# A change to a kernel

A Trainium2 kernel in Tile. Each change is traced through the code before it is run; then its result is given, and at the end why.

## The inputs

From the reference program:

~~~python
D_MODEL = 1024
BATCH = 1
SEQ = 256
DEPTH = 1
N_META = 16
BLOCK = 128
PAD_FRONT = BLOCK - N_META
N_HEADS = 8
QK_NOPE = 64
QK_ROPE = 32
V_DIM = 64
Q_LORA = 256
KV_LORA = 128
ROPE_THETA = 10000.0
ATTN_SCALE = (QK_NOPE + QK_ROPE) ** -0.5
ATTN_WIDTH = N_HEADS * V_DIM
CONV_DIM = 512
CONV_GROUPS = 8
CONV_W = 3
MIX_WIDTH = ATTN_WIDTH + CONV_DIM
IN_COLS = Q_LORA + KV_LORA + QK_ROPE + 3 * CONV_DIM
SPLITS = [Q_LORA, Q_LORA + KV_LORA, Q_LORA + KV_LORA + QK_ROPE,
          Q_LORA + KV_LORA + QK_ROPE + CONV_DIM, Q_LORA + KV_LORA + QK_ROPE + 2 * CONV_DIM]
N_GROUPS = 4
EXPERTS_PER_GROUP = 8
N_EXPERTS = N_GROUPS * EXPERTS_PER_GROUP
TOP_K = 2
D_FF = 256
EPS = 1e-6
NEG_INF = -1e30
LRU_WIDTH = D_MODEL
LRU_BLOCKS = 16
LRU_BLOCK_W = LRU_WIDTH // LRU_BLOCKS
LRU_C = 8.0
CONV_W_2 = 4
ATT_HEADS = 16
ATT_HEAD_DIM = 64
ATT_WIDTH = ATT_HEADS * ATT_HEAD_DIM
Q_BLOCK = 128
D_FF_2 = 4 * D_MODEL
PLE_DIM = 256
NORM_EPS = 1e-6
IN_WIDTH = sum(IN_SPLITS)
def setup_inputs(seed=0):
    out = dict(first_inputs(seed))
    for name, value in second_inputs(seed + 1).items():
        if name != "x":
            out[name + "_2"] = value
    return out
def setup_inputs(seed=0):
    import zlib
    import numpy as np
    out = dict(_drawn_inputs(seed))
    spreads = {}
    factors = {'b_group_router': 4.257,
     'b_expert_router': 2.755,
     'norm_mix_g_2': 7.537,
     'conv_b_2': 3.743,
     'b_rgate_2': 31.076,
     'b_igate_2': 23.48,
     'norm_mlp_g_2': 16.132,
     'norm_ple_g_2': 200.0,
     'norm_final_g_2': 22.251,
     'p_2': 8.426,
     'w_ple_gate_2': 18.304,
     'w_ple_2': 8.485}
    for name, (base, spread) in spreads.items():
        noise = np.random.default_rng([zlib.crc32(name.encode()), seed]).standard_normal(out[name].shape)
        drawn = base * np.exp(spread * noise) if base else spread * noise
        out[name] = __import__('jax').numpy.asarray(drawn.astype(out[name].dtype))
    for name, factor in factors.items():
        out[name] = (out[name] * factor).astype(out[name].dtype)
    return out
~~~

## The kernel

This version passes the check below. Parts that the changes do not touch are left out, as marked.

~~~python
from contextlib import ExitStack
from itertools import chain as chain_iter, zip_longest
import concourse.bass as bass
import concourse.tile as tile
from concourse import mybir
F32 = mybir.dt.float32
F32R = mybir.dt.float32r
BF16 = mybir.dt.bfloat16
I32 = mybir.dt.int32
ACTF = mybir.ActivationFunctionType
ALU = mybir.AluOpType
AX = mybir.AxisListType
# ... lines 13 to 15 left out
T = 256
# ... lines 17 to 20 left out
NE = 128 // C
NG = 32 // NE
def body(tc, I, out):
# ... lines 24 to 28 left out
    small = ctx.enter_context(tc.tile_pool(name="small", bufs=4))
    w_a = ctx.enter_context(tc.tile_pool(name="w_a", bufs=5))
    psum = ctx.enter_context(tc.tile_pool(name="psum", bufs=8, space=PSUM))
    def bank(name="ps"):
        return psum.tile([128, 512], F32, tag="ps", name=name)
# ... lines 34 to 75 left out
    def rsqrt_steps(ms, eng=dve):
        p, n = ms.shape
        t = small.tile([p, 4 * n], F32, tag=f"rs{p}_{n}", name="rs")
# ... lines 79 to 103 left out
    def rsqrt(ms, eng=dve):
        y, steps = rsqrt_steps(ms, eng)
        for _ in steps:
            pass
        return y
    def gain():
        r = []
        for hf in range(2):
# ... lines 112 to 115 left out
            r.append(ps)
        return r
    class Weights:
# ... lines 119 to 125 left out
        def add(self, src, pattern=None, **kw):
# ... lines 127 to 129 left out
            self.todo.append(split)
# ... lines 131 to 140 left out
        def half(self, ap):
            w = self.slot().rearrange("p (c f) -> p c f", c=4)
            nc.sync.dma_start(w, ap.rearrange("(c p) f -> p c f", p=128))
            for c in range(2):
                self.add(w[:, 2 * c:2 * c + 2, :], "p (c f) -> p c f", c=2)
        def split(self):
            t = self.hlpool.tile([128, 2, 1024], F32R, tag="hl", name="hl", bufs=3)
            hl, los = self.todo.pop(0)([t[:, 0, :], t[:, 1, :]])
            self.done.append(hl)
# ... lines 150 to 154 left out
        def next(self, flush=True):
            while self.todo and len(self.done) <= self.ahead:
                self.split()
            if flush:
                self.flush()
            return self.done.pop(0)
# ... lines 161 to 164 left out
    class Late:
        def __init__(self):
            self.q = []
        def add(self, f, delay=1):
            self.q.append((delay, f))
        def step(self):
            q, self.q = self.q, []
            for d, f in q:
                if d > 1:
                    self.q.append((d - 1, f))
                    continue
                g = f() if callable(f) else f
                if g is not None and next(g, self) is not self:
                    self.q.append((1, g))
# ... lines 179 to 181 left out
    def copy_hi(hi, lo, src, g=None, eng=dve):
        if g is None:
            act.copy(hi, src)
# ... lines 185 to 193 left out
    def phase1(pk, pe_, pq, pc, ph, pa, pools, w_g, w_i):
# ... lines 195 to 236 left out
        def conv_tiles(hf):
            tiles = []
            for c0 in (928, 1440, 416):
# ... lines 240 to 242 left out
                tiles.append(w)
# ... lines 244 to 256 left out
        W.todo.append(split_ukv)
# ... lines 258 to 267 left out
        for c in range(2):
            W.todo.append(lambda hl, c=c: split_uq(hl, c))
# ... lines 270 to 290 left out
        def vectors(row, n, dst):
            ps = bank("vT")
            pe.transpose(ps[:, 0:n], row, ident[0:n, 0:n])
            act.copy(dst, ps[:, 0:n])
# ... lines 295 to 306 left out
        for j in (0, 2, 1):
# ... lines 308 to 310 left out
            if j == 0:
                pe.transpose(pst[7][:, 288:296], grow, ident[0:8, 0:8])
                act.copy(gT, pst[7][:, 288:296])
# ... lines 314 to 336 left out
        def proj(w, t0, n, ps, rows=False):
            mm24(ps, lambda k, c: w[k][:, c, :], lambda k, c: hnT[k][:, c, t0:t0 + n], rows)
        class TokenSums:
            def __init__(self, n, last, toks, beside=None):
                self.n, self.last, self.toks, self.beside = n, last, toks, beside
# ... lines 342 to 345 left out
            def sum(self, j):
                if j == 0:
                    self.ps = self.beside.ps[:, 4:8] if self.beside else bank("psn")
                for k, (t0, w) in enumerate(self.toks):
                    pe.matmul(self.ps[0:w, k:k + 1], lhsT=self.sq[j][:, t0:t0 + w], rhs=ones_n[self.n],
                              start=j == 0 and k == 0 and not self.beside, stop=j == self.last, skip_group_check=True)
# ... lines 352 to 383 left out
        def piece(t0, n, ps):
            w = W.next(False)
# ... lines 386 to 419 left out
        def fill(n=1):
            for _ in range(n):
                next(filler, None)
        nkv, nq = TokenSums(128, 0, TOKS), TokenSums(256, 1, ((0, 128), (128, 128)))
        pckv = bank("pckv")[:, 0:TP]
        proj(W.next(), 0, TP, pckv, True)
# ... lines 426 to 431 left out
        proj(W.next(), 0, TP, pkpe)
# ... lines 433 to 436 left out
        for j in range(2):
            pcq = bank("pcq")[:, 0:T]
            proj(W.next(), NM, T, pcq)
# ... lines 440 to 450 left out
        act.copy(kr, pkpe[0:64, :])
        dve.tensor_tensor(kr, kr, rbT[0:64, :], op=ALU.mult)
        fill()
        for i in range(2):
            act.copy(xres[:, i, :].rearrange("t (c p) -> t c p", c=8), xn[:, i, :].rearrange("t (p c) -> t c p", c=8))
# ... lines 456 to 466 left out
        act.copy(fb, fbp)
# ... lines 468 to 474 left out
        ukv = W.next()
        pool.tensor_copy(kT[64:96, 6:8, :], t1.unsqueeze(1).to_broadcast([32, 2, TP]))
        for j in range(4):
            ps = bank("pk")[:, 0:TP]
            mm3(ps, [u[:, 128 * j:128 * j + 128] for u in ukv], ckv, True, True)
            for k in range(2):
                hs = slice(64 * k, 64 * k + 64)
                dve.tensor_tensor(kT[0:64, 2 * j + k, :], ps[hs, :], fb[hs, :], op=ALU.mult)
# ... lines 483 to 487 left out
        for j, (_, n) in enumerate(TOKS):
# ... lines 489 to 496 left out
        uq = [W.next(), W.next()]
# ... lines 498 to 506 left out
        for j in range(2):
# ... lines 508 to 512 left out
            for h in range(4):
                hs = slice(32 * h, 32 * h + 32)
                (pool if h % 2 else dve).tensor_tensor(qT[64:96, 4 * j + h, :], q1[hs, :], q2[hs, :], op=ALU.add)
            for i in range(2):
                ps = uqmm(128 * (2 * j + i))
                act.copy(qT[0:64, 4 * j + 2 * i, :], ps[0:64, :])
                act.copy(qT[0:64, 4 * j + 2 * i + 1, :], ps[64:128, :])
# ... lines 520 to 523 left out
        def scores(h):
# ... lines 525 to 527 left out
            for i in range(2):
# ... lines 529 to 532 left out
                sc.append(ps)
# ... lines 534 to 548 left out
        def turn(h):
# ... lines 550 to 557 left out
            act.copy(pta, p1[:, 0:384])
            act.copy(ptm, p2[0:16, 0:T])
            pts[h] = pta, ptm
        def values(h):
# ... lines 562 to 574 left out
            if h % 2 == 1:
                j = h // 2
                los.append(copy_hi(mrg[1][:, 0, j, :], mrg[1][:, 1, j, :], pso[0][:, 0:T], vT[:, 19 + j:20 + j]))
# ... lines 578 to 587 left out
        def out_mm(half, n, w, ps, i, hf):
            mm3(ps[i][hf], [mrg[half][:, k, n, 128 * i:128 * i + 128] for k in range(2)],
# ... lines 590 to 598 left out
        for n in range(4):
            w = W.next()
# ... lines 601 to 610 left out
        for n in range(2):
            w = W.next()
# ... lines 613 to 638 left out
        def evacuate(i, hf):
            cs = hsl[hf]
            dve.scalar_tensor_tensor(mix[:, i, cs], pm[i][hf], fa[:, i:i + 1], mix[:, i, cs], op0=ALU.mult, op1=ALU.add)
            act.activation(pm[i][hf], mix[:, i, cs], ACTF.Square, scale=1.0 / 32, accum_out=ss[:, i, hf:hf + 1])
            pool.tensor_tensor(my[:, i, :].rearrange("t (c p) -> t p c", c=8)[:, 64 * hf:64 * hf + 64, :],
                               mix[:, i, cs].rearrange("t (p c) -> t p c", c=8),
                               gpost[:, cs].rearrange("t (p c) -> t p c", c=8), op=ALU.mult)
        def add_mixed(i):
            for hf, cs in enumerate(hsl):
                dve.scalar_tensor_tensor(xres[:, i, cs], my[:, i, cs], ys[i], xres[:, i, cs], op0=ALU.mult, op1=ALU.add)
                act.activation(mix[:, i, cs], xres[:, i, cs], ACTF.Square, scale=1.0 / 32, accum_out=ss2[:, i, hf:hf + 1])
                yield
        chains = [chain(0), chain(1)]
        def token_chunk(i, c):
            return hn2T[:, c, 128 * i:128 * i + 128], xps[i][c // 4][:, 128 * (c % 4):128 * (c % 4) + 128], gfT[:, c:c + 1]
        def factor():
            m = small.tile([128, 2], F32, tag="mr", name="mr", bufs=1)
            dve.tensor_tensor(m, ss2[:, :, 0], ss2[:, :, 1], op=ALU.add)
            y, g = rsqrt_steps(m)
            yield y
            for _ in g:
                yield y
        w = [W.next(), W.next()]
        lgp = bank("lgp")[:, 0:72].rearrange("p (i e) -> p i e", i=2)
        for i in range(2):
            for hf in range(2):
                for n in range(2):
                    out_mm(1, 2 + n, w[n], pm, i, hf)
                if i and hf:
                    for _ in range(4):
                        next(chains[0])
                evacuate(i, hf)
        for i in range(2):
            xps[i] = [bank("xps") for _ in range(2)]
            to_features(xps, xres, i, ident, True)
        mixed = chain_iter(add_mixed(0), add_mixed(1))
        for _ in chains[0]:
            next(chains[1], None)
        next(mixed)
        for _ in chains[1]:
            pass
        to_features(xps, my, 0, dg[0], False)
        to_features(xps, my, 1, dg[1], False)
        for _ in mixed:
            pass
        times_gain(hn2T[:, 0:4, 0:128], xps[0][0], 0)
        for i, c in [(0, 4), (0, 5), (0, 6), (0, 7), (1, 0), (1, 1), (1, 2), (1, 3)]:
            d, p, g = token_chunk(i, c)
            act.activation(d, p, ACTF.Copy, scale=g)
        for _ in range(12):
            pe.matmul(lgp.rearrange("p i e -> p (i e)")[:, 0:64], lhsT=identb, rhs=identb[:, 0:64], start=True, stop=True)
        for k, r in enumerate(factor()):
            if k in (1, 3, 5, 7):
                d, p, g = token_chunk(1, 4 + k // 2)
                dve.tensor_scalar(d, p, g, None, op0=ALU.mult)
        for i in range(2):
            for c in range(8):
                pe.matmul(lgp[:, i, :], lhsT=hn2T[:, c, 128 * i:128 * i + 128], rhs=rw[:, c, :],
                          start=c == 0, stop=c == 7)
        return hn2T, lgp, r
    def moe(px, pools, hn2T, lgp, r, w_b):
        W = Weights(pools, None)
        def xcol(ps, b, i):
            return ps[b % 4][:, 256 * (b // 4) + 128 * i:256 * (b // 4) + 128 * i + 128]
        def half(name, dt=F32):
            return px.tile([128, 512], dt, tag="half", name=name, bufs=1)
        def load_up(aps, cuts=(0, 8)):
            ws = [W.slot().rearrange("p (c f) -> p c f", c=8) for _ in aps]
            for a, b in zip(cuts, cuts[1:]):
                for w, ap in zip(ws, aps):
                    nc.sync.dma_start(w[:, a:b, :], ap.rearrange("(p c) f -> p c f", c=8)[:, a:b, :])
            return ws
        def load_down(aps, cuts=(0, D)):
            ws = [W.slot().rearrange("p (c f) -> p c f", c=2) for _ in aps]
            for a, b in zip(cuts, cuts[1:]):
                for w, ap in zip(ws, aps):
                    nc.sync.dma_start(w[:, :, a:b], ap.rearrange("(p c) f -> p c f", c=2)[:, :, a:b])
            return ws
        parts = (0, 512, 768, D)
        def load_group(g):
            cut = ((0, 4, 8), parts) if g == NG - 1 else ((0, 8), (0, D))
            ap = [[I[nm][0, NE * g + j] for j in range(NE)] for nm in ("w_gate", "w_up", "w_down")]
            if g == 0:
                *gate, shg, shu, last = load_up(ap[0][:-1] + [I["w_sh_gate"][0], I["w_sh_up"][0]] + ap[0][-1:])
                return (shg, shu), ([gate + [last], load_up(ap[1])], load_down(ap[2]))
            return [load_up(ap[0]), load_up(ap[1], cut[0])], load_down(ap[2], cut[1])
        (shg, shu), g0 = load_group(0)
        groups = [g0]
# ... lines 727 to 733 stand in the diff
                pe.matmul(psh[k][j], lhsT=(shg, shu)[k][:, c, 128 * j:128 * j + 128], rhs=hn2T[:, c, :],
                          start=c == 0, stop=c == 7)
        shared_up(0, 0)
        def st(n, name):
            return px.tile([128, 2, n], F32, tag=f"st{n}", name=name, bufs=6)
        def by_group(a):
            return a.rearrange("p i (g e) -> p i g e", g=4)
        temps = half("temps")
        lg = temps[:, 0:72].rearrange("p (i e) -> p i e", i=2)
        for i in range(2):
            dve.scalar_tensor_tensor(lg[:, i, :], lgp[:, i, :], r[:, i:i + 1], rb, op0=ALU.mult, op1=ALU.add)
        def first_max(val, m, eq, k, oh):
            sh = list(val.shape)
            def bc(a):
                return a.unsqueeze(len(sh) - 1).to_broadcast(sh)
            rmp = ramp[:, 0:sh[-1]].unsqueeze(1)
            if len(sh) == 4:
                rmp = rmp.unsqueeze(1)
            dve.reduce_max(m, val, axis=AX.X)
            yield
            dve.tensor_tensor(eq, val, bc(m), op=ALU.is_equal)
            yield
            dve.tensor_tensor(eq, eq, rmp.to_broadcast(sh), op=ALU.mult)
            yield
            dve.reduce_max(k, eq, axis=AX.X)
            yield
            dve.tensor_tensor(oh, eq, bc(k), op=ALU.is_equal)
            yield
        el = by_group(lg[:, :, 4:36])
        m1, m2, kx = [st(4, nm) for nm in ("m1", "m2", "kx")]
        el2, eq, oh1, oh2 = [temps[:, 72 + 64 * k:136 + 64 * k].rearrange("p (i e) -> p i e", i=2) for k in range(4)]
        gm, gk, geq, ge, ohg = px.tile([128, 2], F32, name="gm"), px.tile([128, 2], F32, name="gk"), st(4, "geq"), \
            st(4, "ge"), st(4, "ohg")
        def experts():
            yield from first_max(el, m1, by_group(eq), kx, by_group(oh1))
            dve.scalar_tensor_tensor(by_group(el2), by_group(oh1), NEG, el, op0=ALU.mult, op1=ALU.add)
            yield
            yield from first_max(by_group(el2), m2, by_group(eq), kx, by_group(oh2))
            dve.tensor_tensor(eq, oh1, oh2, op=ALU.add)
            yield
        def best_group():
            gv = lg[:, :, 0:4]
            yield from first_max(gv, gm, geq, gk, ohg)
            dve.tensor_tensor(ge, gv, gm.unsqueeze(2).to_broadcast([128, 2, 4]), op=ALU.subtract)
            act.activation(ge, ge, ACTF.Exp)
            yield
        for _ in zip_longest(experts(), best_group()):
            pass
        og = ohg.unsqueeze(3).to_broadcast([128, 2, 4, 8])
        ohb = px.tile([128, 2, 32], BF16, name="ohb")
        dve.tensor_tensor(by_group(ohb), by_group(eq), og, op=ALU.mult)
        rkp = bank("rkp")[:, 0:64].rearrange("p (i e) -> p i e", i=2)
        pe.matmul(rkp[:, 0, :], lhsT=ltb, rhs=ohb[:, 0, :], start=True, stop=True)
        pe.matmul(rkp[:, 1, :], lhsT=onesb, rhs=ohb[:, 0, :], start=True, stop=False)
        pe.matmul(rkp[:, 1, :], lhsT=ltb, rhs=ohb[:, 1, :], start=False, stop=True)
        e2 = px.tile([128, 2], F32, name="e2")
        dve.tensor_tensor(m2, m2, m1, op=ALU.subtract)
        act.activation(m2, m2, ACTF.Exp)
        rk = px.tile([128, 2, 32], F32, name="rk")
        dve.scalar_tensor_tensor(rk, rkp, 1.0, ohb, op0=ALU.add, op1=ALU.mult)
        def dispatch(g):
            S = px.tile([128, 2, 128], F32, tag="S", name="S", bufs=1)
            es = slice(NE * g, NE * g + NE)
            dve.tensor_tensor(S.rearrange("p i (e c) -> p i e c", e=NE),
                              rk[:, :, es].unsqueeze(3).to_broadcast([128, 2, NE, C]),
                              slot1.unsqueeze(1).unsqueeze(1).to_broadcast([128, 2, NE, C]), op=ALU.is_equal)
            return S
        def gather(S):
            xg = px.tile([128, 8, 128], F32, tag="xg", name="xg", bufs=1)
            for hf in range(2):
                ps = bank("xgp")
# ... lines 805 to 815 stand in the diff
        dve.reciprocal(gw, gw)
        dve.tensor_tensor(m2, m2, ohg, op=ALU.mult)
        dve.reduce_sum(e2, m2, axis=AX.X)
        dve.tensor_scalar(w1, e2, 1.0, None, op0=ALU.add)
        dve.reciprocal(w1, w1)
        dve.tensor_tensor(w1, w1, gw, op=ALU.mult)
        dve.tensor_tensor(e2, w1, e2, op=ALU.mult)
        cw = px.tile([128, 2, 32], F32, name="cw")
        for a, b in ((oh1, w1), (oh2, e2)):
            dve.tensor_tensor(a, a, b.unsqueeze(2).to_broadcast([128, 2, 32]), op=ALU.mult)
        dve.tensor_tensor(oh1, oh1, oh2, op=ALU.add)
        dve.tensor_tensor(by_group(cw), by_group(oh1), og, op=ALU.mult)
        cwo = px.tile([128, 2, 32], F32, name="cwo")
        dve.scalar_tensor_tensor(cwo, rk, float(C), cw, op0=ALU.is_gt, op1=ALU.mult)
        for i in range(2):
            dve.tensor_scalar(cwo[:, i, :], cwo[:, i, :], r[:, i:i + 1], None, op0=ALU.mult)
        def slots(S):
            ps = bank("stp")
            for i in range(2):
                pe.transpose(ps[:, 128 * i:128 * i + 128], S[:, i, :], ident)
            for i in range(2):
                pe.matmul(ps[:, 256:256 + NE], lhsT=S[:, i, :], rhs=cw[:, i, NE * g:NE * g + NE],
                          start=i == 0, stop=i == 1)
            for i in range(2):
                pe.matmul(ps[:, 256 + NE:257 + NE], lhsT=S[:, i, :], rhs=r[:, i:i + 1], start=i == 0, stop=i == 1)
            ST = px.tile([128, T], F32 if g < NG - 1 else F32R, tag="ST", name="ST", bufs=1)
            act.copy(ST, ps[:, 0:T])
            cs = small.tile([128, NE + 2], F32, tag="cws", name="cws")
            dve.tensor_tensor(cs[:, 0:NE], ps[:, 256:256 + NE], qmask, op=ALU.mult)
            dve.reduce_sum(cs[:, NE:NE + 1], cs[:, 0:NE], axis=AX.X)
            rs = cs[:, NE + 1:NE + 2]
            dve.tensor_copy(rs, ps[:, 256 + NE:257 + NE])
            dve.tensor_tensor(cs[:, NE:NE + 1], cs[:, NE:NE + 1], rs, op=ALU.mult)
            return ST, cs[:, NE:NE + 1], rs
        def gemm1(ws, xg, ps, c0=0, c1=8):
            for c in range(c0, c1):
                for j in range(NE):
                    pe.matmul(ps[C * j:C * j + C, :], lhsT=xg[:, c, C * j:C * j + C],
                              rhs=ws[j][:, c, :], start=c == 0, stop=c == 7, tile_position=(0, C * j))
        xps = []
        def x_features(k):
            xps.append(bank("xT"))
# ... lines 858 to 867 stand in the diff
                pe.transpose(ps[:, c, :], hv[:, c, :], ident)
            hidT = px.tile([128, 2, 128], F32, tag="hidT", name="hidT", bufs=1)
            act.copy(hidT, ps)
            return hidT
        def gemm2(wd, hidT, a, b):
            ps = bank("py")[:, 0:b - a]
            cs = slice(a, b)
            for c in range(2):
                for j in range(NE):
                    pe.matmul(ps[C * j:C * j + C, :], lhsT=hidT[:, c, C * j:C * j + C], rhs=wd[j][:, c, cs],
                              start=c == 0, stop=c == 1, tile_position=(0, C * j))
            return ps
        def acc(i, a, b):
            return yacc[i][a // 512][:, a % 512:a % 512 + b - a]
        def scatter(ST, y, a, b):
            for k, part in enumerate(y):
                for i in range(2):
                    pe.matmul(acc(i, a, b), lhsT=ST[:, 128 * i:128 * i + 128], rhs=part, start=False,
                              stop=k == len(y) - 1, skip_group_check=True)
        def shared_rest():
            shared_up(0, 1, 2)
            ps = bank("rsb")[:, 0:T]
            for i in range(2):
                pe.matmul(ps[:, 128 * i:128 * i + 128], lhsT=r[:, i:i + 1].to_broadcast([128, 128]), rhs=ident,
                          start=True, stop=True)
            rT = px.tile([128, T], F32, tag="S", name="rT", bufs=1)
            act.copy(rT, ps)
            for j in range(2):
                shared_up(1, j)
            hs = half("hs").rearrange("p (c t) -> p c t", c=2)
            for j in range(2):
                dve.tensor_tensor(hs[:, j, :], psh[0][j], rT, op=ALU.mult)
                act.activation(hs[:, j, :], hs[:, j, :], ACTF.Silu)
                dve.tensor_tensor(hs[:, j, :], hs[:, j, :], rT, op=ALU.mult)
                dve.tensor_tensor(hs[:, j, :], hs[:, j, :], psh[1][j], op=ALU.mult)
            return hs
        def shared_down(hs):
            for i in range(2):
                for hf in range(2):
                    for c in range(2):
                        pe.matmul(yacc[i][hf], lhsT=hs[:, c, 128 * i:128 * i + 128],
                                  rhs=shd[:, c, 512 * hf:512 * hf + 512], start=c == 0, stop=c == 1)
        def decay():
            lt = px.tile([128, 8, 8], F32, tag="hidT", name="lt", bufs=1)
            lam = vT2[:, 56:64]
            la, th, n_, d_, e_, s_, s2, pl = [lt[:, k, :] for k in range(8)]
            act.activation(la, lam, ACTF.Abs)
            act.activation(th, la, ACTF.Tanh, scale=1.0 / 32)
            dve.tensor_scalar(n_, th, -1.0, 1.0, op0=ALU.mult, op1=ALU.add)
            dve.tensor_scalar(d_, th, 1.0, None, op0=ALU.add)
            dve.reciprocal(d_, d_)
            dve.tensor_tensor(e_, n_, d_, op=ALU.mult)
            for _ in range(4):
                dve.tensor_tensor(e_, e_, e_, op=ALU.mult)
            dve.tensor_scalar(s_, e_, 2.0, None, op0=ALU.add)
            dve.reciprocal(s_, s_)
            dve.tensor_tensor(s_, s_, e_, op=ALU.mult)
            dve.tensor_tensor(s2, s_, s_, op=ALU.mult)
            dve.memset(pl, 1.0 / 15)
            for k in (13, 11, 9, 7, 5, 3, 1):
                dve.tensor_tensor(pl, pl, s2, op=ALU.mult)
                dve.tensor_scalar(pl, pl, 1.0 / k, None, op0=ALU.add)
            dve.tensor_tensor(pl, pl, s_, op=ALU.mult)
            dve.tensor_scalar(la, lam, -1.0, 0.0, op0=ALU.mult, op1=ALU.max)
            dve.scalar_tensor_tensor(la, pl, 2.0, la, op0=ALU.mult, op1=ALU.add)
            dve.tensor_scalar(cpl[:, 0, :], la, -8.0, None, op0=ALU.mult)
            dve.tensor_scalar(cpl[:, 1, :], la, 4.0, None, op0=ALU.mult)
        rmi = px.tile([1, 1], I32, name="rmi")
        def most():
            rmx = px.tile([128, 1], F32, name="rmx")
            dve.reduce_max(rmx, rk, axis=AX.XY)
            ps = bank("rmxp")
            pe.transpose(ps[0:1, 0:128], rmx, ident)
            dve.reduce_max(rmi, ps[0:1, 0:128], axis=AX.X)
        def beyond():
            n_max = nc.values_load(rmi, min_val=0, max_val=T)
            with tc.If(n_max > C):
                with tc.For_i(0, 32, 1) as e:
                    hb = half("hb").rearrange("p (f i t) -> p f i t", f=2, i=2)
                    for fh in range(2):
                        hid = px.tile([128, 256], F32, tag="S", name="hid", bufs=1)
                        for k, nm in enumerate(("w_gate", "w_up")):
                            w = px.tile([128, 8, 128], F32, tag="xg", name="bw", bufs=1)
                            nc.sync.dma_start(w, I[nm][0][bass.ds(e, 1)].rearrange(
                                "e (p c) f -> (e p) c f", c=8)[:, :, 128 * fh:128 * fh + 128])
                            for i in range(2):
                                po = bank("bps")[:, 0:128]
                                for c0 in range(0, 8, 2):
                                    ps = bank("bhc")[:, 0:256]
                                    for c in range(2):
                                        pe.transpose(ps[:, 128 * c:128 * c + 128], hv[i][:, c0 + c, :], ident)
                                    hc = px.tile([128, 2, 128], F32, tag="hidT", name="hc", bufs=1)
                                    times_gain(hc, ps, c0)
                                    for c in range(2):
                                        pe.matmul(po, lhsT=hc[:, c, :], rhs=w[:, c0 + c, :],
                                                  start=c0 + c == 0, stop=c0 + c == 7)
                                hi = hid[:, 128 * i:128 * i + 128]
                                if k == 0:
                                    act.activation(hi, po, ACTF.Silu, scale=r[:, i:i + 1])
                                else:
                                    dve.scalar_tensor_tensor(hi, po, cwo[:, i, 0:1], hi, op0=ALU.mult, op1=ALU.mult)
                        for i in range(2):
                            ps = bank("bht")[:, 0:128]
                            pe.transpose(ps, hid[:, 128 * i:128 * i + 128], ident)
                            act.copy(hb[:, fh, i, :], ps)
                    for fh in range(2):
                        w = px.tile([128, D], F32, tag="xg", name="bw", bufs=1)
                        nc.sync.dma_start(w, I["w_down"][0][bass.ds(e, 1), 128 * fh:128 * fh + 128, :].rearrange(
                            "e p f -> (e p) f"))
                        for i in range(2):
                            for hf in range(2):
                                pe.matmul(yacc[i][hf], lhsT=hb[:, fh, i, :], rhs=w[:, 512 * hf:512 * hf + 512],
                                          start=False, stop=fh == 1, skip_group_check=True)
# ... lines 981 to 994 stand in the diff
                gps = gain()
                sl = W.slot()
                gpf, sqs = sl[:, 0:D], sl[:, D:2 * D]
                for hf in range(2):
# ... lines 999 to 1007 stand in the diff
                x_features(0)
                gemm1(up[1], xg, pu, 4)
                x_features(1)
# ... lines 1011 to 1031 stand in the diff
        cuts = list(zip(parts, parts[1:]))
        def gained(k, i):
            a, b = cuts[k]
            dve.tensor_tensor(hn[:, i, a:b], acc(i, a, b), gpf[:, a:b], op=ALU.mult)
        def finish(k, ps):
            a, b = cuts[k]
            cs = slice(a, b)
            y = [half("yhi", F32R)[:, 0:b - a], ylo[:, 0:b - a]]
            copy2(*y, ps)
            scatter(ST, y, a, b)
            for i in range(2):
# ... lines 1043 to 1052 stand in the diff
        dg = px.tile([128, 128], F32, tag="S", name="dg", bufs=1)
        ys, steps = [], []
        for i in (1, 0):
            m = small.tile([128, 1], F32, tag="st", name="st")
            dve.reduce_sum(m, ss[:, i, :], axis=AX.X)
            y_, k = rsqrt_steps(m)
            ys.append(y_)
            steps.append(k)
            for _ in range(2 + i):
                next(k)
        for _ in steps[0]:
            next(steps[1], None)
        dve.tensor_scalar(dg, ident, ys[0], None, op0=ALU.mult)
        for _ in steps[1]:
            pass
        hv, xv = [a.rearrange("t (h f) -> t h f", h=2) for a in (hn[:, 0, :], xnat[:, 0, :])]
        for c in range(2):
            gained(2, 1 - c)
            cs = slice(256 * c, 256 * c + 256)
            dve.scalar_tensor_tensor(hv[:, :, cs], hv[:, :, cs], ys[1], xv[:, :, cs], op0=ALU.mult, op1=ALU.add)
        for b in (0, 4, 1, 5, 2, 6, 3, 7):
            pe.matmul(xcol(xps, b, 1), lhsT=hn[:, 1, 128 * b:128 * b + 128], rhs=dg,
                      start=False, stop=b >= 4, skip_group_check=True)
        for b in (0, 4, 1, 5, 2, 6, 3, 7):
            pe.transpose(xcol(xps, b, 0), hn[:, 0, 128 * b:128 * b + 128], ident)
        return xps
    def block2(px, xps):
        W = Weights([w_a], px)
        w_in = I["w_in_2"][0]
        def sect(k):
            return w_in[:, 1024 * k:1024 * k + 1024]
        def all_cols(ap):
            for t in range(ap.shape[1] // 256):
                W.cols(ap[:, 256 * t:256 * t + 256])
        all_cols(sect(0))
        gates = [px.tile([128, 8, 128], F32, name=f"gate{k}") for k in range(2)]
        pt = px.tile([128, 2, 256], F32, name="pt")
        maskT = px.tile([128, 128], BF16, name="maskT")
        negtri = px.tile([128, 128], F32R, name="negtri")
        negone = px.tile([128, 128], F32R, name="negone")
        def h4(name, dt=F32):
            return px.tile([128, 4, T], dt, tag="h4", name=name, bufs=20)
        def sm(name):
            return px.tile([128, T], F32, tag="sm", name=name, bufs=8)
        class Big:
            def __init__(self, name, dt=F32, now=True):
                self.name, self.dt, self.t = name, dt, {}
                if now:
                    self.half(0), self.half(1)
            def half(self, k):
                if k not in self.t:
                    self.t[k] = h4(self.name, self.dt)
                return self.t[k]
            def __call__(self, c):
                return self.half(c // 4)[:, c % 4, :]
        vT = vT2
        xT = xres.rearrange("p i (c t) -> p (i c) t", t=T)
        def acc4(name):
            t = [bank(name) for _ in range(4)]
            return lambda b: t[b % 4][:, T * (b // 4):T * (b // 4) + T]
        class Norm:
            def __init__(self):
                self.t = []
            def square(self, src, t=None, keep=False):
                sq = sm("sq") if t is None else t
                act.activation(sq, src, ACTF.Square)
                if keep or not self.t:
                    self.t.append(sq)
                else:
                    pool.tensor_tensor(self.t[0], self.t[0], sq, op=ALU.add)
            def sum(self):
                self.ps = bank("st")
                sq = [a for t in self.t for a in ([t] if len(t.shape) == 2 else [t[:, k, :] for k in range(2)])]
                for k, a in enumerate(sq):
                    for i in range(2):
                        pe.matmul(self.ps[:, i:i + 1], lhsT=a[:, 128 * i:128 * i + 128], rhs=ones_n[D],
# ... lines 1129 to 1131 left out
            def spread(self):
# ... lines 1133 to 1137 left out
                act.copy(self.rT, ps)
        late = Late()
        def piece():
            w = W.next(False)
# ... lines 1142 to 1144 left out
        def blocks(x, fn, fill=None, delay=()):
            for b in range(8):
# ... lines 1147 to 1149 left out
                if fill is not None:
                    next(fill, None)
# ... lines 1152 to 1169 left out
        for hf in range(2):
            for kh in range(2):
                W.half(w_in[512 * kh:512 * kh + 512, 4096 + 512 * hf:4096 + 512 * hf + 512])
# ... lines 1173 to 1217 left out
        next(mixed)
# ... lines 1219 to 1231 left out
        def recurrence():
            for hf in range(2):
                rt, it, a0, tt = [h4(f"lru{k}") for k in range(4)]
                for w, dst, bias in ((gates[0], rt, 40), (gates[1], it, 48)):
                    for b in range(4):
                        ps = bank("pg")[:, 0:T]
# ... lines 1238 to 1274 left out
        for hf in range(2):
            pv = [bank("pv2") for _ in range(2)]
            for n in range(4):
# ... lines 1278 to 1282 left out
                next(rec, None)
# ... lines 1284 to 1287 left out
        for _ in rec:
            pass
# ... lines 1290 to 1294 left out
        half = [slice(64 * e, 64 * e + 64) for e in range(2)]
        def att_z(b):
            z = [bank("z") for _ in range(2)]
            for e, hs in enumerate(half):
                pe.matmul(z[e][:, 0:256], lhsT=kT(b)[hs, 0:128], rhs=qT(b)[hs, :], start=True, stop=False, **mm)
            for e, hs in enumerate(half):
                pe.matmul(z[e][:, 256:384], lhsT=kT(b)[hs, 128:256], rhs=qT(b)[hs, 128:256], start=False, stop=False, **mm)
# ... lines 1302 to 1305 left out
            for e in range(2):
# ... lines 1307 to 1315 left out
                sp.append((hi, lo))
            zs[b], sps[b] = z, sp
        def att_sum(b):
            z, sp = zs.pop(b), sps.pop(b)
            ats[b] = []
            for e in range(2):
# ... lines 1322 to 1326 left out
                at = px.tile([128, 384], F32, tag="at", name="at", bufs=4)
                act.activation(at, z[e][:, 0:384], ACTF.Exp)
                ats[b].append(at)
        def att_v(b):
            at = ats.pop(b)
            po = bank("po2")[:, 0:T]
            for i in range(2):
                for e, hs in enumerate(half):
                    vs = slice(128 * (b % 4) + 64 * e, 128 * (b % 4) + 64 * e + 64)
                    pe.matmul(po[hs, 128 * i:256], lhsT=v[b // 4][:, i, vs], rhs=at[e][:, 256 * i:256 + 128 * i],
# ... lines 1337 to 1356 left out
        next(att)
# ... lines 1358 to 1360 left out
        def att_and_yl():
            for k in range(8):
                next(att)
                if k in (4, 6):
                    j = k // 2 - 2
                    copy2(ylh[0].half(j), ylh[1].half(j), yl.t[j])
                yield
        blocks(hT, scaled(sa), att_and_yl())
        next(att)
# ... lines 1370 to 1382 left out
        for _ in att:
            pass
# ... lines 1385 to 1388 left out
        w = [W.next(), W.next()]
        W.ahead = 2
        for b in range(8):
# ... lines 1392 to 1395 left out
            act.copy(pw(b), ps)
# ... lines 1397 to 1408 left out
        def down(b, u, w, first, last):
            pa_ = acc(b)
            mm3(pa_, [a[:, 128 * b:128 * b + 128] for a in w], u, first and b < 4, last and b >= 4, True)
# ... lines 1412 to 1441 left out
        w = [W.next()]
        W.eng = pool
        w.append(W.next())
# ... lines 1445 to 1458 left out
        xg = {}
# ... lines 1460 to 1470 left out
        def turn(b):
            for i in range(2):
                if b % 4 == 0:
                    fin[i][b // 4] = bank("fin")
                pe.transpose(fin[i][b // 4][:, 128 * (b % 4):128 * (b % 4) + 128], xg[b][:, 128 * i:128 * i + 128],
                             ident)
        def f_ple(b, ps):
# ... lines 1478 to 1485 left out
            xg[b] = g
# ... lines 1487 to 1492 left out
        for _ in tail:
            pass
        ov = out[0].rearrange("(a p) d -> p a d", p=128)
        for hf in range(2):
# ... lines 1497 to 1549 left out
~~~

## The check

Each version is built for the chip and then run in the instruction-level simulator with its race detector on. The run must end, and the outputs must be finite and agree with the reference within bounds. A version can fail by a data race, a semaphore race, a deadlock, NaN or inf, wrong values, a read of memory that it has not written, or a refusal by the build. The simulator fills memory that was never written with NaN and refuses most reads of bytes that still belong to an earlier tile. Tile gives a tile its slot at its first write; tiles of one tag take their slots in the order in which the code first writes them, while other ready work may be reordered; a deadlock over slots is found when the kernel is built.

## Change 1, to the kernel above

~~~diff
--- before.py
+++ after.py
@@ -727,7 +727,7 @@
         hv = [xres[:, i, :].rearrange("t (c p) -> t c p", c=8) for i in range(2)]
         shd = W.slot().rearrange("p (c f) -> p c f", c=2)
         nc.sync.dma_start(shd, I["w_sh_down"][0].rearrange("(c p) f -> p c f", c=2))
-        groups += [load_group(g) for g in range(1, NG // 2)]
+        groups.append(load_group(1))
         psh = [[bank("psh")[:, 0:T] for _ in range(2)] for _ in range(2)]
         def shared_up(k, j, c0=0, c1=8):
             for c in range(c0, c1):
@@ -805,11 +805,16 @@
                 for c in range(4):
                     for i in range(2):
                         pe.matmul(ps[:, 128 * c:128 * c + 128], lhsT=hv[i][:, 4 * hf + c, :], rhs=S[:, i, :], start=i == 0, stop=i == 1)
+                yield
                 times_gain(xg[:, 4 * hf:4 * hf + 4, :], ps, 4 * hf)
+                yield
+            yield xg
+        def gather_all(S):
+            *_, xg = gather(S)
             return xg
         shared_up(0, 1, 0, 2)
         S = dispatch(0)
-        xg = gather(S)
+        xg = gather_all(S)
         gw = px.tile([128, 2], F32, name="gw")
         w1 = px.tile([128, 2], F32, name="w1")
         dve.reduce_sum(gw, ge, axis=AX.X)
@@ -858,10 +863,10 @@
             for b in (k, k + 4):
                 pe.matmul(xcol(xps, b, 1), lhsT=xnat[:, 1, 128 * b:128 * b + 128], rhs=ident,
                           start=b < 4, stop=False, skip_group_check=True)
-        def hidden(pg, pu, cs, rs):
-            hid = px.tile([128, 256], F32, tag="S", name="hid", bufs=1)
+        def hidden(pg, pu, cs, rs, hid):
             act.activation(hid, pg, ACTF.Silu, scale=rs)
             dve.scalar_tensor_tensor(hid, pu, cs, hid, op0=ALU.mult, op1=ALU.mult)
+        def to_rows(hid):
             ps = bank("htp")[:, 0:256].rearrange("p (c s) -> p c s", c=2)
             hv = hid.rearrange("s (p c) -> s c p", c=2)
             for c in range(2):
@@ -981,14 +986,17 @@
                     tmp = px.tile([128, 2, 32], F32, tag="ST", name="roll", bufs=1)
                     dve.tensor_copy(tmp[:, :, 0:31], cwo[:, :, 1:32])
                     dve.tensor_copy(cwo[:, :, 0:31], tmp[:, :, 0:31])
+        def scattered(ST, py):
+            for hf in range(2):
+                y = half("y")
+                (act.copy if hf else dve.tensor_copy)(y, py[hf])
+                yield
+                scatter(ST, [y], 512 * hf, 512 * hf + 512)
+        pend = iter(())
         for g in range(NG):
-            if g == NG // 2:
-                beyond()
-                groups += [load_group(k) for k in range(NG // 2, NG)]
-                S = dispatch(g)
-                xg = gather(S)
             up, wd = groups[g]
-            if g == NG - 1:
+            last = g == NG - 1
+            if last:
                 xnat = w_b.tile([128, 2 * D], F32, tag="w", name="xnat").rearrange("p (i d) -> p i d", i=2)
                 for i in (1, 0):
                     pool.tensor_copy(xnat[:, i, :].rearrange("t (p c) -> t c p", c=8), hv[i])
@@ -999,9 +1007,14 @@
                     act.copy(gpf[:, 512 * hf:512 * hf + 512], gps[hf])
             ps = bank("pab")
             pg, pu = ps[:, 0:256], ps[:, 256:512]
-            gemm1(up[0], xg, pg)
+            gemm1(up[0], xg, pg, 0, 4)
+            next(pend, None)
+            gemm1(up[0], xg, pg, 4)
+            next(pend, None)
             ST, cs, rs = slots(S)
-            if g < NG - 1:
+            if not last:
+                if g:
+                    S = dispatch(g + 1)
                 gemm1(up[1], xg, pu)
             else:
                 gemm1(up[1], xg, pu, 0, 4)
@@ -1011,21 +1024,33 @@
             if g == 0:
                 most()
                 hs = shared_rest()
+                hid = px.tile([128, 256], F32, tag="S", name="hid", bufs=1)
+                hidden(pg, pu, cs, rs, hid)
+                hidT = to_rows(hid)
+                yacc = [[bank("yacc") for _ in range(2)] for _ in range(2)]
+                shared_down(hs)
+            else:
+                hid = half("hid")[:, 0:256]
+                hidden(pg, pu, cs, rs, hid)
+                if not last:
+                    nxt = gather(S)
+                    next(nxt)
+                hidT = to_rows(hid)
+                if not last:
+                    next(nxt)
+                    *_, xg = nxt
+            if not last:
+                pend = scattered(ST, [gemm2(wd, hidT, 512 * hf, 512 * hf + 512) for hf in range(2)])
+                next(pend)
+            if g == 0:
+                for _ in pend:
+                    pass
+                beyond()
+                groups += [load_group(k) for k in range(2, NG)]
+                S = dispatch(1)
+                xg = gather_all(S)
             elif g == 1:
                 decay()
-            hidT = hidden(pg, pu, cs, rs)
-            if g + 1 < NG and g + 1 != NG // 2:
-                S = dispatch(g + 1)
-                xg = gather(S)
-            if g + 1 < NG:
-                if g == 0:
-                    yacc = [[bank("yacc") for _ in range(2)] for _ in range(2)]
-                    shared_down(hs)
-                py = [gemm2(wd, hidT, 512 * hf, 512 * hf + 512) for hf in range(2)]
-                for hf in range(2):
-                    y = half("y")
-                    (act.copy if hf else dve.tensor_copy)(y, py[hf])
-                    scatter(ST, [y], 512 * hf, 512 * hf + 512)
         hn = W.slot().rearrange("p (i d) -> p i d", i=2)
         ylo = px.tile([128, 512], F32R, tag="xg", name="ylo", bufs=1)
         ss = small.tile([128, 2, 3], F32, tag="ss6", name="ss6", bufs=1)
@@ -1043,10 +1068,13 @@
                 act.activation(sqs[:, cs], acc(i, a, b), ACTF.Square, scale=1.0 / 32, accum_out=ss[:, i, k:k + 1])
                 if k < 2:
                     gained(k, i)
-        x_features(2)
+        ps = [gemm2(wd, hidT, *cuts[0])]
         for k in range(3):
-            finish(k, gemm2(wd, hidT, *cuts[k]))
-        x_features(3)
+            if k < 2:
+                ps.append(gemm2(wd, hidT, *cuts[k + 1]))
+            finish(k, ps[k])
+            if k:
+                x_features(k + 1)
         ps = bank("idle")
         for _ in range(34):
             pe.matmul(ps[:, 0:128], lhsT=identb, rhs=identb, start=True, stop=True)
~~~

### Trace

1. The hunks in order.
   - Prefetch: only `load_group(1)` before the loop (weight slots).
   - `gather` becomes a generator, with `gather_all` draining it (tag `xg`, banks `xgp`).
   - `hidden` is split into `hidden(..., hid)` and `to_rows` (bank `htp`, tag `hidT`).
   - `scattered` is new (tag `half`, banks `py`); the mid-loop `beyond` block goes.
   - `gemm1(up[0])` is split 0–4 and 4–8 with `next(pend, None)` between; `dispatch(g + 1)` moves up (tag `S`).
   - Group 0 runs `beyond()` at its end; later groups take `hid` from tag `half`.
   - The tail emits `gemm2` one piece ahead and moves `x_features(2)` and `x_features(3)`.

2. Weight loads. The order of `W.slot()` calls was group 0, shd, 1 to NG/2-1, then the rest. It is now group 0, shd, 1, then 2 to NG-1. The sequence is identical, and `xnat`, `sl` and `hn` still follow all of it. What changes is that group 1's 3·NE tiles are live across the `tc.If`. Must group 1 wait for a slot freed only after the If? Group 0's gate, up and down and shd are all read before `beyond()`: `gemm1`, `shared_rest`, `gemm2` and `shared_down` are emitted earlier. So every older slot can be freed; group 1 needs room for 3·NE tiles (12 if C is 32). The list of `pools` that `moe` is given and the value of C are left out. Nothing printed shows a shortage.

3. The generator `gather`. Per half: one bank, matmuls, yield, `times_gain`, yield; after both, `yield xg`. The values are None four times, then xg. In `gather_all`, `*_, xg` takes the fifth. In the loop, the first `next(nxt)` runs the matmuls of half 0, the second its `times_gain`, and `*_, xg = nxt` receives None, None, xg. Both halves of the tile are written and the name is right.

4. Tag `xg`, one slot. In group g≥1 the new tile is first written by the first `times_gain`, after `gemm1(up[1], xg, pu)` has been emitted. In group 0 the order is xg(0), the `bw` tiles of `beyond`, then xg(1) from `gather_all`. No old reader comes after a new writer.

5. Tag `S`, one slot. Group 0: S(0), `rT`, `hid`, then inside the If `hid`, then S(1). S(0)'s last readers are in `slots(S)`, before `rT`. `rT`'s last reader is the `hs` multiply, before `hid`. In group 1, `if g:` writes S(2) after `slots(S)` has read S(1). Last trip: g=NG-2 makes S(NG-1), and g=NG-1 makes none. Could the early dispatch overwrite a tile still needed? `slots` and the earlier gather are S(g)'s only readers, and both are emitted first. Closed by `ST, cs, rs = slots(S)` standing above it.

6. Tag `half`, one slot. Order in group 0: temps, hs, y0, y1. `shared_down(hs)` precedes `next(pend)`. The drain does scatter y0, write y1, yield, scatter y1. `hb` in `beyond` follows. Group 1: both `next(pend, None)` calls find an exhausted generator, then `hid`, read by the transposes of `to_rows`, then y0 at `next(pend)`. Group 2: after chunks 0–3 the first call scatters y0 and writes y1; after chunks 4–7 the second scatters y1. Only then is `hid` taken. In the last group pend from NG-2 empties likewise, `hid` comes next, and `yhi` in `finish` after `to_rows`. The cycle is clean.

7. Tags `ST` and `hidT`. `slots` writes ST(g) after the second `next(pend, None)`, so the scatters with ST(g-1) are emitted before it. In group 0 the drain precedes `roll`. `scattered` holds its own ST as an argument. `decay` now takes `lt` after `gemm2` has read hidT(1); hidT(2) comes later. No tile is wanted after its successor.

8. Banks, 8 in all. Group 0: four `psh`, `pab`, `stp`, then `rmxp` and `rsb` is at most 8, and `psh` is freed by the `hs` arithmetic before the four `yacc`. Middle group: yacc 4, with `pab`, `stp`, `xgp`, `htp`, second `xgp`, `py` 2. `pab` is freed by `hidden`, the first `xgp` by the second `next(nxt)`, `htp` by `act.copy(hidT, ps)`. Each need is met by a reader already emitted.

9. Last group: yacc 4, pending py1, two `gps`, `pab` give 8, and `stp` is a ninth. Does it cycle? `stp` needs py1 or a `gps` freed. `gps` is freed by `act.copy(gpf...)`, which needs the slot `sl`; py1 by the ACT copy of y1. At that point group NG-2's weights have all been read, and the last group's gate tiles are released by `gemm1(up[0])`, whose second part waits only for the DVE copy y0 through scatter y0. None of these waits on `stp`. It closes unless slots are very few.

10. Tail. x_features 0 and 1 hold two banks, yacc four. py0 and py1 make 8; `finish(0)` copies py0 out, then py2 takes a bank. `finish(1)` frees py1 for xps2, `finish(2)` frees py2 for xps3. `xps` is still appended in order 0, 1, 2, 3. `idle` needs `yacc[i][0]`, last read by `finish(0)` and `gained(0, i)`. Pieces 0–512, 512–768 and 768–1024 keep their indices.

11. Accumulation flags. The Trainium skill's PSUM page says a start clears the bits of the whole bank on the written quadrants. pg and pu share bank `pab`: does the split let pu start inside pg's sum? Chunks 4–7 of pg all precede `gemm1(up[1], xg, pu...)`, and the scatters between go to yacc. yacc starts in `shared_down`, then scatter and `beyond` add with `start=False`. All bits needed are set.

12. `beyond` earlier. It reads `rmi` from `most()`, and `cwo`, `r`, `hv`, yacc: all written in or before group 0. Its rolling of `cwo` has no later reader in the shown loop. `hv` is rebound only after the loop; `to_rows` has its own. The sum into yacc does not depend on which group comes first.

13. Legality. `hid` on `half` is fp32 SBUF, as the old tile was; ACT and DVE read PSUM, and no GpSimd operand lies in PSUM. Tag maxima do not grow.

14. Weighing. The riskiest places are group 1's weights live over the If and the ninth bank of the last group. The first closes because group 0 frees all its slots beforehand, the second through `act.copy(gpf...)` and the y1 copy. The forecast is a pass, with a residual deadlock risk over the left-out slot count.

Verdict before the run: it passes the check (chance of passing: 80 in 100).

### Result

The version passed the check. It also gave the right result on a Trainium2 chip.

## Why change 1 passed

A near version deadlocked:

~~~text
DeadlockException: Deadlock detected!
Tile w_1834 (needed by I-1838, InstDMACopy from kernel.py::709) is waiting for a slot of tag 'w' (without tag= or offset=, a tile's tag is its name) of pool 'w_c6' (bufs=1); all of that tag's slots are held by w_1785.
If the tiles on a line above must be live at the same time, raise bufs= for their tag or give some of them another tag.
  line 1574, in kernel: with _tile.TileContext(nc) as tc:
~~~

From that version to this one:

~~~diff
--- before.py
+++ after.py
@@ -728,5 +728,5 @@
         shd = W.slot().rearrange("p (c f) -> p c f", c=2)
         nc.sync.dma_start(shd, I["w_sh_down"][0].rearrange("(c p) f -> p c f", c=2))
-        groups += [load_group(g) for g in range(1, NG // 2)]
+        groups.append(load_group(1))
         psh = [[bank("psh")[:, 0:T] for _ in range(2)] for _ in range(2)]
         def shared_up(k, j, c0=0, c1=8):
@@ -1047,5 +1047,5 @@
                     pass
                 beyond()
-                groups += [load_group(k) for k in range(NG // 2, NG)]
+                groups += [load_group(k) for k in range(2, NG)]
                 S = dispatch(1)
                 xg = gather_all(S)
~~~

The tightest place is the weight prefetch ahead of `beyond()`, whose body is `tc.If`. Tile schedules an `If` as one unit that nothing outside interleaves with. The failure shown indicates further that, in a `tc.manual_schedule()` region like this kernel's, a load traced before it cannot wait for a slot whose last reader comes after it.

This change moves `beyond()` from `g == NG // 2` to the end of group 0. In the old kernel groups 0 to NG/2-1 were consumed before the `If`, so `load_group(g) for g in range(1, NG // 2)` could wait for their slots.

The near version keeps that prefetch with `beyond()` moved. With the slot count, which is left out here, some load of group 2 or later then needs a slot of a group whose matmuls stand after the `If`. The message fits: `w_1834`, written by a DMA of `load_up`, waits for the one slot of `w_c6`, held by `w_1785`. That the holder is an earlier prefetched group's tile is likely; the message does not say.

`groups.append(load_group(1))` leaves only group 1 ahead of the `If`; its loads can take slots released by group 0, whose readers `gemm1`, `gemm2`, `shared_rest` and `shared_down` all precede `beyond()`. `load_group(k) for k in range(2, NG)` comes after it. The rule comes from the behaviour of Tile's `If`, slots and `tc.manual_schedule()`, and the message. The near version gave no program; this one also gave the right result on the chip.

The trace in hindsight. Step 2 decided it. It asked whether group 1 must wait for a slot freed only after the `If`, and closed that because group 0's weights are all read before `beyond()`. It did not say that a longer prefetch would deadlock.



Steps 2 and 9 rested on the left-out slot count, and step 2 also on C; the build settles both doubts, as it found no cycle for group 1's tiles or for the ninth bank `stp`.

To carry over. When a `tc.If` block is moved earlier among prefetched loads, check for each load traced before it that the last readers of the slot it takes are also traced before it.
